# A change to a kernel

A Trainium2 kernel in raw Bass. Each change is traced through the code before it is run; then its result is given, and at the end why.

## The inputs

From the reference program:

~~~python
D_MODEL = 1024
BATCH = 1
SEQ = 1024
DEPTH = 2
CTX_LEN = 256
GRID_W = 64
N_MIXERS = 2
EPS = 1e-6
N_MOD = 6
POOL_WINDOWS = (2, 4, 8, 16)
POOL_GROUPS = 4
POOL_GROUP_DIM = D_MODEL // POOL_GROUPS
MLSTM_HEADS = 8
MLSTM_V_DIM = D_MODEL // MLSTM_HEADS
MLSTM_QK_DIM = MLSTM_V_DIM // 2
MLSTM_QK_WIDTH = MLSTM_HEADS * MLSTM_QK_DIM
MLSTM_V_WIDTH = MLSTM_HEADS * MLSTM_V_DIM
MLSTM_IN_WIDTH = 2 * MLSTM_QK_WIDTH + 2 * MLSTM_V_WIDTH + 4 * MLSTM_HEADS
MLSTM_CHUNK = 64
D_FF = ((8 * D_MODEL // 3 + 255) // 256) * 256
CONV_K = 3
N_POOL_LAYERS = (DEPTH + 1) // 2
N_MLSTM_LAYERS = DEPTH // 2
kernel_name = 'hybrid_pool_mlstm_dit_block'
_drawn_inputs = setup_inputs
def setup_inputs(seed: int = 0) -> dict:
    key = jax.random.key(seed)
    ks = jax.random.split(key, 20)
    nrm = jax.random.normal
    f32 = jnp.float32
    b_gate = jnp.concatenate([0.1 * nrm(ks[10], (N_MLSTM_LAYERS, 2 * MLSTM_HEADS), f32),
                              3.0 + 0.5 * nrm(ks[11], (N_MLSTM_LAYERS, 2 * MLSTM_HEADS), f32)], axis=-1)
    return {
        'x': nrm(ks[0], (BATCH, SEQ, D_MODEL), f32),
        'c': nrm(ks[1], (BATCH, D_MODEL), f32),
        'ctx': nrm(ks[2], (BATCH, CTX_LEN, D_MODEL), f32),
        'c_ctx': nrm(ks[3], (D_MODEL,), f32),
        'mod_w': nrm(ks[4], (DEPTH, D_MODEL, N_MOD * D_MODEL), f32) * D_MODEL ** -0.5,
        'mod_b': 0.02 * nrm(ks[5], (DEPTH, N_MOD * D_MODEL), f32),
        'norm_g': 1.0 + 0.05 * nrm(ks[6], (DEPTH, 4, D_MODEL), f32),
        'pool_w': nrm(ks[7], (N_POOL_LAYERS, POOL_GROUPS, POOL_GROUP_DIM, POOL_GROUP_DIM), f32) * POOL_GROUP_DIM ** -0.5,
        'pool_scale': 1.0 + 0.05 * nrm(ks[8], (N_POOL_LAYERS, D_MODEL), f32),
        'mlstm_w_in': nrm(ks[9], (N_MLSTM_LAYERS, D_MODEL, MLSTM_IN_WIDTH), f32) * D_MODEL ** -0.5,
        'mlstm_b_gate': b_gate,
        'mlstm_conv_w': nrm(ks[12], (N_MLSTM_LAYERS, CONV_K, CONV_K, 1, 2 * MLSTM_QK_WIDTH), f32) / CONV_K,
        'mlstm_conv_b': 0.02 * nrm(ks[13], (N_MLSTM_LAYERS, 2 * MLSTM_QK_WIDTH), f32),
        'mlstm_w_out': nrm(ks[14], (N_MLSTM_LAYERS, MLSTM_V_WIDTH, D_MODEL), f32) * MLSTM_V_WIDTH ** -0.5,
        'ffn_w_in': nrm(ks[15], (DEPTH, D_MODEL, 2 * D_FF), f32) * D_MODEL ** -0.5,
        'ffn_conv_w': nrm(ks[16], (DEPTH, CONV_K, CONV_K, 1, D_FF), f32) / CONV_K,
        'ffn_conv_b': 0.02 * nrm(ks[17], (DEPTH, D_FF), f32),
        'ffn_w_out': nrm(ks[18], (DEPTH, D_FF, D_MODEL), f32) * D_FF ** -0.5,
    }
def setup_inputs(seed=0):
    import zlib
    import numpy as np
    out = dict(_drawn_inputs(seed))
    spreads = {}
    factors = {'ctx': 2.817, 'mlstm_conv_b': 5.006, 'ffn_conv_b': 5.22}
    for name, (base, spread) in spreads.items():
        noise = np.random.default_rng([zlib.crc32(name.encode()), seed]).standard_normal(out[name].shape)
        drawn = base * np.exp(spread * noise) if base else spread * noise
        out[name] = jnp.asarray(drawn.astype(out[name].dtype))
    for name, factor in factors.items():
        out[name] = (out[name] * factor).astype(out[name].dtype)
    return out
~~~

## The kernel

This version passes the check below. Parts that the changes do not touch are left out, as marked.

~~~python
from contextlib import ExitStack
import numpy as np
import concourse.bass as bass
from concourse import mybir
F32 = mybir.dt.float32
F32R = mybir.dt.float32r
ALU = mybir.AluOpType
ACT = mybir.ActivationFunctionType
P = 128
D = 1024
KT = D // P
TX = 1024
TC = 256
GRID = {"x": (16, 64), "c": (1, 256)}
TOK = {"x": TX, "c": TC}
# ... lines 16 to 18 left out
CH = 128
# ... lines 20 to 22 left out
PAD = 8
WT = 3072
CREDIT = 2
# ... lines 26 to 28 left out
PM_MODB, PM_G, PM_PS, PM_MCV, PM_GB, PM_EPS = 0, 96, 160, 168, 248, 249
# ... lines 30 to 32 left out
        self.index, self.stream, self.layer = index, stream, layer
        self.T = TOK[stream]
        self.R, self.W = GRID[stream]
        self.chunks = max(1, self.T // 512)
        self.cw = self.T // self.chunks
        self.j0 = index * FT
        self.k0 = k0
        self.y0 = y0
        self.tap0 = tap0
        self.taps = taps_of(stream)
# ... lines 43 to 54 left out
def build(nc, a):
    with ExitStack() as ctx:
        sems = {}
        def sem(name):
            if name not in sems:
                sems[name] = ctx.enter_context(nc.semaphore(name))
            return sems[name]
        base = (nc.sbuf_base + 63) // 64 * 64
        def at(name, offset, shape, dt=F32):
            return nc.alloc_sbuf_tensor_at(name, shape, dt, offset=base + offset)
        H_HI, H_LO, Y_AT, RAW, W_HI, W_LO, WORK = 0, 32768, 65536, 98304, 122880, 147456, 172032
        SMALL = WORK + 32768
        hx_hi = at("hx_hi", H_HI, [P, KT, TX], F32R)
        hx_lo = at("hx_lo", H_LO, [P, KT, TX], F32R)
        y_x = at("y_x", Y_AT, [P, KT, TX])
# ... lines 70 to 74 left out
        y_c = at("y_c", H_LO + 16384, [P, KT, TC])
        res_c = at("res_c", H_LO + 24576, [P, KT, TC])
        raw = at("raw", RAW, [P, 2, WT])
        w_hi = at("w_hi", W_HI, [P, 2, WT], F32R)
        w_lo = at("w_lo", W_LO, [P, 2, WT], F32R)
        modw = at("modw", RAW, [P, 4, 2048])
        in_c = at("in_c", W_HI + 8192, [P, KT, TC])
        mix_in_c = at("mix_in_c", W_HI + 16384, [P, KT, TC])
        mix_out_c = at("mix_out_c", W_LO, [P, KT, TC])
        pool_w = at("pool_w", W_LO + 8192, [P, 4, 2, 256])
        inv_x = at("inv_x", W_LO + 16384, [P, 4, 64])
        inv_c = at("inv_c", W_LO + 16384 + 1024, [P, 4, 256])
        modrow = at("modrow", W_LO + 21504, [P, 512])
        acc = at("acc", WORK, [P, TX])
        prod = at("prod", WORK + 4096, [P, TX])
        a_hi = at("a_hi", WORK + 8192, [P, 2, TX], F32R)
        a_lo = at("a_lo", WORK + 16384, [P, 2, TX], F32R)
        sq = at("sq", WORK, [P, 2, TX])
# ... lines 93 to 99 stand in the diff
        mc_hi = at("mc_hi", WORK + 8192, [P, KT, TC], F32R)
        mc_lo = at("mc_lo", WORK + 16384, [P, KT, TC], F32R)
        k_c = at("k_c", WORK + 24576, [P, 4, TC])
        stage = at("stage", WORK + 28672, [P, 2, 384])
        NT = NCH * CH
        gates = at("gates", WORK, [P, NT])
        gtmp = at("gtmp", WORK + 5120, [P, NT])
        logf = at("logf", WORK + 10240, [P, NT])
        gcum = at("gcum", WORK + 15360, [P, NT])
# ... lines 109 to 126 left out
        masks = at("masks", WORK + 12288, [P, 2, CH])
# ... lines 128 to 131 left out
        def little(name, shape, dt=F32):
            t = at(name, small[0], shape, dt)
            small[0] += (4 * int(np.prod(shape[1:])) + 31) // 32 * 32
            return t
        prm = little("prm", [P, N_PRM])
        fcv = little("fcv", [P, 2 * FT, 10])
        modt = little("modt", [P, 2, 96])
        der = little("der", [P, 2, 2, 4, KT])
# ... lines 140 to 146 stand in the diff
        def scratch(name, shape):
            return nc.dram_tensor(name, shape, F32, kind="Internal").ap()
        x_scr = scratch("x_scr", (2, P, KT, TX))
        xc_scr = scratch("xc_scr", (P, KT, TC))
        hc_scr = scratch("hc_scr", (P, KT, TC))
        v_scr = scratch("v_scr", (NCH, P, 1024))
        o_scr = scratch("o_scr", (8, P, 1024))
        row_scr = scratch("row_scr", (2, 64, NT))
        al_scr = scratch("al_scr", (64, NCH))
        def bank(b0, T):
# ... lines 157 to 165 stand in the diff
            c0 = layer * 48 + sec * 8
            return modt[:, 0 if s == "x" else 1, c0:c0 + 8]
        def derived(layer, which, s, d):
            return der[:, layer, 0 if s == "x" else 1, which, d:d + 1]
        def shift(layer, which, s, d):
            c0 = layer * 48 + 24 * which + d
            return modt[:, 0 if s == "x" else 1, c0:c0 + 1]
        def prmc(c):
            return prm[:, c:c + 1]
        norms = {}
        for n, key in enumerate(["c_in", "x_in", "c_mix", "c_pre2", "x_mix", "x_pre2", "x_ffn0",
                                 "c_ffn", "c_pre1", "x_pre1", "x_mlstm", "x_pre2b", "x_out"]):
            norms[key] = n
        posts = {k: n for n, k in enumerate(["c_mix", "x_mix", "x_ffn0", "c_ffn", "x_mlstm", "x_out"])}
        pres = {k: n for n, k in enumerate(["c_pre2", "x_pre2", "c_pre1", "x_pre1", "x_pre2b"])}
        splits = {k: n for n, k in enumerate(["x_pre2", "c_pre1", "x_pre1", "x_pre2b"])}
# ... lines 182 to 195 left out
        for t in range(8):
# ... lines 197 to 200 left out
            for n in range(NCH):
                cw = w if n >= 2 else max(0, min(16, 3 * t + 3) - m0) * P
# ... lines 203 to 223 left out
        def _(sp):
# ... lines 225 to 234 left out
                sp.wait_ge(sem("lo_in"), K + 1)
# ... lines 236 to 249 left out
            sp.wait_ge(sem("w_in_used"), FT + CREDIT)
            sp.wait_ge(sem("x_out"), 16 * KT)
# ... lines 252 to 256 left out
            sp.wait_ge(sem("xc_out"), 16 * KT)
            sp.dma_start(res_c[:], xc_scr).then_inc(sem("resc_in"), 16)
            for t in range(12):
                K = K_MIN + t
                tile(K, a["mlstm_w"][t], K % 2)
                if K == K_GATE:
                    sp.wait_ge(sem("rows_ready"), 3)
                    for n, src in enumerate((gr, ga)):
                        sp.dma_start(row_scr[n], src[0:64, :]).then_inc(sem("rows_out"), 16)
                    sp.dma_start(al_scr, gend[0:64, 3, :]).then_inc(sem("rows_out"), 16)
                    sp.wait_ge(sem("rows_out"), 48)
                    for dr in range(2):
                        for par in range(2):
                            src = al_scr[32 * dr + par:32 * dr + 8:2, :]
# ... lines 271 to 277 left out
                    for u, (dr, n) in enumerate(units):
# ... lines 279 to 282 left out
                        if n >= 2:
                            for par in range(2):
                                rows = slice(32 * dr + par, 32 * dr + 8, 2)
                                src = row_scr[0, rows, n * CH:n * CH + CH]
                                sp.dma_start(dmat[:, u % 2, 4 * par:4 * par + 4, :],
                                             src.unsqueeze(0).broadcast_to([P, 4, CH])).then_inc(sem(f"row_in{u % 2}"), 16)
                                src = row_scr[1, rows, n * CH:n * CH + CH]
                                sp.dma_start(qa[64 * par:64 * par + 64, u % 2],
                                             src.unsqueeze(0).broadcast_to([64, 4, CH])).then_inc(sem(f"row_in{u % 2}"), 16)
# ... lines 292 to 298 left out
            sp.wait_ge(sem("x_out"), 32 * KT)
            sp.dma_start(res_x[:], x_scr[1]).then_inc(sem("res_in"), 16)
            the_rest(p2)
            sp.wait_ge(sem("w_in_used"), 3 * FT + CREDIT)
            sp.wait_ge(sem("x_out"), 48 * KT)
            sp.dma_start(res_x[:], x_scr[0]).then_inc(sem("res_in"), 16)
            for d in range(KT):
                sp.wait_ge(sem("post_done"), 8 * posts["x_out"] + d + 1)
                sp.dma_start(a["out"][:, d, :], y_x[:, d, :]).then_inc(sem("out_done"), 16)
            sp.wait_ge(sem("out_done"), 16 * KT)
        @block.tensor
        def _(pe):
            def triple(out, whi, wlo, hhi, hlo, first, last):
                pe.matmul(out, whi, hhi, start=first, stop=False)
# ... lines 313 to 328 stand in the diff
                    pe.wait_ge(sem(f"modw_in{q % 4}"), 16 * (q // 4 + 1))
                    for g in range(4):
                        mm = pe.matmul(ps[32 * g:32 * g + 32, 0, :], c_pad[:, k, :], modw[:, q % 4, 512 * g:512 * g + 512],
                                       start=(k == 0), stop=(k == KT - 1), tile_position=(0, 32 * g))
                    mm.then_inc(sem("modw_used"), 1)
                pe.wait_ge(sem("modrow_ready"), r + 1)
                if r >= 1:
                    pe.wait_ge(sem("mod_done"), r)
                for b in range(4):
                    mm = pe.transpose(ps[:, 2, P * b:P * b + P], modrow[:, P * b:P * b + P], ident[:])
                mm.then_inc(sem("modcol_ready"), 1)
            def mixer(s, first):
# ... lines 341 to 346 stand in the diff
                        pe.wait_ge(sem("mix_in_ready"), first + 2 * g + 2)
                    if first + d >= 2:
# ... lines 349 to 371 stand in the diff
                                            h_hi[:, k, cs], h_lo[:, k, cs], k == 0, k == KT - 1)
                        mm.then_inc(sem("g_done" if part == 0 else "w_in_used"), 1)
                def project_out(j, par):
                    s = (p.k0 + par) % 2
                    pe.wait_ge(sem("a_lo_ready"), j + (p.j0 + 1))
                    pe.wait_ge(sem("lo_out"), j + (p.k0 + 1 + CREDIT))
                    for d in range(KT):
                        pe.wait_ge(sem("y_added"), j * 8 + (8 * p.y0 + d + 7))
                        ws = slice(2048 + P * d, 2048 + P * d + P)
                        for c in range(p.chunks):
                            cs = slice(c * p.cw, c * p.cw + p.cw)
# ... lines 383 to 389 stand in the diff
                    project_in(i * 2 + 2, 0)
                    project_out(i * 2 + 1, 1)
                project_in(FT - 1, 1)
                project_out(FT - 2, 0)
# ... lines 394 to 399 stand in the diff
            for r in range(3):
                mod_round(r)
            mixer("c", 0)
            norm("c_mix", TC)
            norm("c_pre2", TC)
            mod_round(3)
            mixer("x", KT)
            norm("x_mix", TX)
            mod_round(4)
            norm("x_pre2", TX)
            mod_round(5)
            p0, p1, p2 = PASSES
            ffn(p0, hx_hi, hx_lo, 8 * splits["x_pre2"])
# ... lines 413 to 416 left out
            norm("c_pre1", TC)
            norm("x_pre1", TX)
            pe.wait_ge(sem("pre_lo"), 8 * splits["c_pre1"] + 8)
            e = 0
            for t in range(8):
                K = K_MIN + t
                s = K % 2
                pe.wait_ge(sem("lo_in"), K + 1 + CREDIT)
                pe.wait_ge(sem("lo_out"), K + 1 + CREDIT)
# ... lines 426 to 438 stand in the diff
                    mm.then_inc(sem("qk_done"), 1)
                    if m >= 4:
                        if m >= 5:
                            pe.wait_ge(sem("kctap_done"), 2 * (m - 4))
                        for k in range(KT):
                            mm = triple(ps[:, 4, 0:TC], wcol(0, k, m, 1), wcol(1, k, m, 1), mc_hi[:, k, :], mc_lo[:, k, :],
                                        k == 0, k == KT - 1)
                        mm.then_inc(sem("kc_done"), 1)
                while e < len(evacs) and evacs[e][0] == t:
# ... lines 448 to 450 left out
                    hi, lo, t0 = (hx_hi, hx_lo, (n - 2) * CH) if n >= 2 else (mc_hi, mc_lo, n * CH)
                    out = ps[:, 5 + e % 3, 0:w]
                    for k in range(KT):
                        pe.matmul(out, hi[:, k, t0:t0 + CH], wcol(0, k, m0, w // P), start=(k == 0), stop=False)
                        pe.matmul(out, hi[:, k, t0:t0 + CH], wcol(1, k, m0, w // P), start=False, stop=False)
                        mm = pe.matmul(out, lo[:, k, t0:t0 + CH], wcol(0, k, m0, w // P), start=False, stop=(k == KT - 1))
                    mm.then_inc(sem("vo_done"), 1)
                    e += 1
            K, s = K_GATE, K_GATE % 2
            pe.wait_ge(sem("lo_in"), K + 1 + CREDIT)
            pe.wait_ge(sem("qtap_done"), 8 * 8)
            for part, (T, hi, lo) in enumerate(((512, hx_hi, hx_lo), (512, hx_hi, hx_lo), (TC, mc_hi, mc_lo))):
                t0 = 512 if part == 1 else 0
                for k in range(KT):
                    mm = triple(ps[:, part, 0:T], w_hi[:, s, P * k:P * k + P], w_lo[:, s, P * k:P * k + P],
                                hi[:, k, t0:t0 + T], lo[:, k, t0:t0 + T], k == 0, k == KT - 1)
            mm.then_inc(sem("gates_done"), 1)
            pe.wait_ge(sem("gates_ready"), 2)
            for n in range(NCH):
                for i, src in enumerate((gc_, gw, gem)):
                    b = 3 * n + i
                    mm = pe.transpose(ps[:, 4 + b // 8, 64 * (b % 8):64 * (b % 8) + 64], src[0:64, n * CH:n * CH + CH], ident[0:64, 0:64])
            mm.then_inc(sem("gcols_done"), 1)
            def k_tile(n, pair):
                return k_x[:, pair, (n - 2) * CH:(n - 1) * CH] if n >= 2 else k_c[:, pair, n * CH:(n + 1) * CH]
            def front(u):
# ... lines 477 to 481 left out
                for pair in range(4):
                    mm = pe.transpose(ps[:, 5, P * pair:P * pair + P], k_tile(n, pair), ident[:])
                mm.then_inc(sem("kt_done"), 1)
                if n >= 2:
# ... lines 486 to 491 left out
                    for pair in range(4):
                        for par in range(2):
                            r = slice(64 * par, 64 * par + 64)
                            t = slice((n - 2) * CH, (n - 1) * CH)
                            mm = pe.matmul(ps[:, par, P * pair:P * pair + P], k_x[r, pair, t], q_x[r, pair, t],
                                           start=True, stop=True)
                    mm.then_inc(sem("s_done"), 1)
            def back(u):
                dr, n = units[u]
                pe.wait_ge(sem(f"v_in{u % 2}"), 16 * (u // 2 + 1))
                if n >= 2:
# ... lines 503 to 508 left out
                    for h in range(HEADS):
                        pair, par = h // 2, h % 2
                        out = ps[:, 2 + h // 3, (P + 1) * (h % 3):(P + 1) * (h % 3 + 1)]
                        pe.matmul(out, dmat[:, u % 2, 4 * par + pair, :], vch[:, u % 2, h, :], start=True, stop=False)
                        mm = pe.matmul(out, qa[:, u % 2, pair, :], state[:, dr, h, :], start=False, stop=True)
# ... lines 514 to 517 left out
                for h in range(HEADS):
                    pair, par = h // 2, h % 2
                    out = ps[64 * par:64 * par + 64, 6 + pair // 3, (P + 1) * (pair % 3):(P + 1) * (pair % 3 + 1)]
                    mm = pe.matmul(out, kw[:, u % 2, 64 * h:64 * h + 64], vch[:, u % 2, h, :], start=True, stop=True)
                mm.then_inc(sem("unit_done"), 1)
            def turn(u):
# ... lines 524 to 530 left out
                for h in range(HEADS):
                    mm = pe.transpose(ps[:, h // 4, P * (h % 4):P * (h % 4) + P], tmp[:, i % 2, P * h:P * h + P], ident[:])
                mm.then_inc(sem("turned"), 1)
# ... lines 534 to 542 left out
            for t in range(3):
# ... lines 544 to 546 left out
                pe.wait_ge(sem("lo_in"), K + 1 + CREDIT)
                pe.wait_ge(sem("lo_out"), K + 1 + CREDIT)
                for d in range(KT):
                    pe.wait_ge(sem("y_added"), 8 * (2 * FT + t) + d + 7)
                    for c in range(2):
                        for k in ks:
                            ws = slice(1024 * (k - 3 * t) + P * d, 1024 * (k - 3 * t) + P * d + P)
                            gh, gl = g_hi[:, 4 * c:4 * c + 4, k, :], g_lo[:, 4 * c:4 * c + 4, k, :]
                            mm = triple(ps[:, 4 + 2 * (d % 2) + c, :], w_hi[:, s, ws], w_lo[:, s, ws], gh, gl,
                                        k == ks[0], k == ks[-1])
                    mm.then_inc(sem("mo_part"), 1)
# ... lines 558 to 562 left out
        def _(act):
            own = [0]
            def chain(ins):
                own[0] += 1
                ins.then_inc(sem("act_own"), 1)
            def own_done():
                act.wait_ge(sem("act_own"), own[0])
            def norm(key, T, src, ready):
                N = norms[key]
                for k in range(KT):
                    ready(k)
# ... lines 574 to 580 stand in the diff
                if r >= 1:
                    act.wait_ge(sem("modcol_ready"), r)
                act.activation(modrow[:], ps[:, 0, :], ACT.Copy).then_inc(sem("modrow_ready"), 1)
                act.wait_ge(sem("modcol_ready"), r + 1)
                view = ps[:, 2, :].rearrange("p (b g x) -> p g b x", b=4, g=4)
                for s in range(2):
                    ins = act.activation(modt[:, s, 16 * r:16 * r + 16].rearrange("p (g b) -> p g b", b=4),
                                         view[:, :, :, s], ACT.Copy)
                ins.then_inc(sem("mod_done"), 1)
            def mixer(s, first):
                T = TOK[s]
                src, dst = (mix_in_x, mix_out_x) if s == "x" else (mix_in_c, mix_out_c)
                act.wait_ge(sem("derived"), 1)
                for k in range(KT):
                    act.wait_ge(sem("pooled"), first + k + 1)
# ... lines 596 to 602 stand in the diff
                norm(f"{s}_mix", TOK[s], lambda k: dst[:, k, :], lambda k: act.wait_ge(sem("mix_out_ready"), first + k + 1))
            def norm_pre(key, s, src, post, dst=None, counter=None):
                def ready(k):
                    act.wait_ge(sem("post_done"), 8 * post + k + 1)
                    if dst is not None:
                        act.dma_start(dst[:, k, :], src[:, k, :]).then_inc(sem(counter), 16)
                norm(key, TOK[s], lambda k: src[:, k, :], ready)
            def pre_hi(key, s, layer, which, src, dst):
                n = pres[key]
                for k in range(KT):
                    act.wait_ge(sem("pre_t"), 8 * n + k + 1)
                    act.activation(dst[:, k, :], src[:, k, :], ACT.Identity, bias=shift(layer, which, s, k))\
                        .then_inc(sem("pre_hi"), 1)
            def hi_in(turn, used, slot):
                act.wait_ge(sem(f"raw_in{slot}"), turn)
                act.wait_ge(sem("w_in_used"), used)
                act.activation(w_hi[:, slot, 0:2048], raw[:, slot, 0:2048], ACT.Copy).then_inc(sem("hi_done"), 1)
            def hi_out(used, slot):
                act.wait_ge(sem("w_out_used"), used)
                act.activation(w_hi[:, slot, 2048:WT], raw[:, slot, 2048:WT], ACT.Copy).then_inc(sem("hi_done"), 1)
            def hi_tile(K):
# ... lines 624 to 627 left out
                act.activation(w_hi[:, slot, 0:2048], raw[:, slot, 0:2048], ACT.Copy).then_inc(sem("hi_done"), 1)
                act.activation(w_hi[:, slot, 2048:WT], raw[:, slot, 2048:WT], ACT.Copy).then_inc(sem("hi_done"), 1)
            def ffn(p):
                def tile(j, par, last=False):
                    act.wait_ge(sem("g_done"), j + (p.j0 + 1))
                    if not (isinstance(j, int) and j + p.j0 == 0):
                        act.wait_ge(sem("a_done"), j + p.j0)
# ... lines 635 to 642 left out
                    act.wait_ge(sem("tap_done"), j * len(p.taps) + (p.tap0 + len(p.taps)))
                    act.activation(acc[:, 0:p.T], acc[:, 0:p.T], ACT.Silu).then_inc(sem("silu_done"), 1)
                    act.wait_ge(sem("a_done"), j + (p.j0 + 1))
                    act.wait_ge(sem("w_out_used"), j + (p.j0 + 1))
                    act.activation(a_hi[:, par, 0:p.T], prod[:, 0:p.T], ACT.Copy).then_inc(sem("a_hi_ready"), 1)
# ... lines 648 to 658 left out
            norm("c_in", TC, lambda k: in_c[:, k, :], lambda k: act.wait_ge(sem("ctx_in"), 16))
# ... lines 660 to 666 left out
                act.wait_ge(sem("pre_t"), k + 1)
                act.activation(mix_in_c[:, k, :], in_c[:, k, :], ACT.Identity, bias=shift(0, 1, "c", k)).then_inc(sem("pre_hi"), 1)
            act.wait_ge(sem("pre_hi"), 8)
# ... lines 670 to 683 left out
            act.wait_ge(sem("w_in_used"), FT + CREDIT)
# ... lines 685 to 694 left out
            for t in range(8):
                hi_tile(K_MIN + t + 1)
                for m in range(3 * t, min(3 * t + 3, 8)):
                    cv = prm[:, PM_MCV + 10 * m:PM_MCV + 10 * m + 10]
                    dst = q_x[:, m, :] if m < 4 else k_x[:, m - 4, :]
                    act.wait_ge(sem("qk_done"), m + 1)
# ... lines 701 to 708 left out
                    act.wait_ge(sem("qtap_done"), 8 * (m + 1))
                    if m == 0:
                        act.wait_ge(sem("pre_lo"), 8 * splits["x_pre1"] + 8)
# ... lines 712 to 750 left out
            act.activation(gtmp[f, :], gtmp[f, :], ACT.Ln, bias=1.0).then_inc(sem("softplus"), 1)
# ... lines 752 to 754 left out
            act.activation(gem[r64, :], gmax[r64, :], ACT.Exp, scale=-1.0).then_inc(sem("gates_ready"), 1)
# ... lines 756 to 759 left out
            for b in range(4):
                w = min(512, 64 * 3 * NCH - 512 * b)
                act.activation(flat[:, 512 * b:512 * b + w], ps[:, 4 + b, 0:w], ACT.Copy).then_inc(sem("cols_ready"), 1)
            def turned(u):
                if u in sec_index:
                    i, c = sec_index[u], units[u][1] - 2
                    act.wait_ge(sem("turned"), i + 1)
                    act.activation(g_hi[:, c, :, :].rearrange("p h t -> p (h t)"), bank(0, 1024), ACT.Copy).then_inc(sem("ghi_ready"), 1)
# ... lines 768 to 781 left out
            norm("x_mlstm", TX, lambda k: y_x[:, k, :], lambda k: act.wait_ge(sem("y_added"), 8 * (2 * FT + 3) + k + 1))
            norm_pre("x_pre2b", "x", y_x, posts["x_mlstm"], x_scr[0], "x_out")
            pre_hi("x_pre2b", "x", 1, 1, y_x, hx_hi)
            ffn(p2)
            norm("x_out", TX, lambda k: y_x[:, k, :], lambda k: act.wait_ge(sem("y_added"), 8 * (p2.y0 + FT) + k + 1))
        @block.vector
        def _(dve):
            own = [0]
            def chain(ins):
                own[0] += 1
                ins.then_inc(sem("dve_own"), 1)
            def own_done():
                dve.wait_ge(sem("dve_own"), own[0])
# ... lines 795 to 803 stand in the diff
                Wp = W + 2 * PAD
                r = norm(f"{s}_in", T)
                z = zpad[:, 0:R * Wp].rearrange("p (r w) -> p r w", w=Wp)
                bufs = [b[:, 0:R * Wp].rearrange("p (r w) -> p r w", w=Wp) for b in (sum_a, sum_b)]
                inv = inv_x if s == "x" else inv_c
                chain(dve.memset(zpad[:], 0.0))
                for k in range(KT):
                    own_done()
                    chain(dve.tensor_tensor(z[:, :, PAD:PAD + W], grid(src[:, k, :], s), grid(r, s), ALU.mult))
                    own_done()
# ... lines 814 to 816 left out
                    for lv in range(levels):
                        lo, hi = PAD - reach[lv], PAD + W + reach[lv]
# ... lines 819 to 831 left out
            def derive(layer):
                dve.wait_ge(sem("mod_done"), 3 * (layer + 1))
                lc = slice(48 * layer, 48 * layer + 48)
                for s in range(2):
                    chain(dve.tensor_tensor(modt[:, s, lc], modt[:, s, lc], prm[:, PM_MODB + 48 * layer:PM_MODB + 48 * layer + 48], ALU.add))
                own_done()
                for s in ("x", "c"):
                    for i, sec in enumerate((1, 2, 4, 5)):
                        g = prm[:, PM_G + 32 * layer + 8 * i:PM_G + 32 * layer + 8 * i + 8]
                        out = der[:, layer, 0 if s == "x" else 1, i, :]
                        if i % 2 == 0:
                            ins = dve.scalar_tensor_tensor(out, mod(layer, sec, s), 1.0, g, ALU.add, ALU.mult)
                        else:
                            ins = dve.tensor_tensor(out, mod(layer, sec, s), g, ALU.mult)
                ins.then_inc(sem("derived"), 1)
# ... lines 847 to 872 stand in the diff
                    .then_inc(sem("lo_out"), 1)
            def lo_tile(K):
                lo_out(2 * K + 2, K % 2)
            def ffn(p, y):
                NTAP = len(p.taps)
                def conv(j, par):
                    s = (p.k0 + par) % 2
                    lo_out(j * 2 + (2 * p.k0 + 2), s)
                    cv = fcv[:, j + p.layer * FT, :]
                    g, ac = grid(bank(0, p.T), p.stream), grid(acc[:, 0:p.T], p.stream)
                    dve.wait_ge(sem("acc_ready"), j + (p.j0 + 1))
                    for i, (r, c) in enumerate(p.taps):
                        out, src = tap_views(ac, g, r, c, p.R, p.W)
                        if i:
                            dve.wait_ge(sem("tap_done"), j * NTAP + (p.tap0 + i))
                        t = tap_index(r, c)
                        dve.scalar_tensor_tensor(out, src, cv[:, t:t + 1], out, ALU.mult, ALU.add).then_inc(sem("tap_done"), 1)
                def gate(j):
                    dve.wait_ge(sem("silu_done"), j + (p.j0 + 1))
                    dve.wait_ge(sem("w_in_used"), j + (p.j0 + 1 + CREDIT))
                    if not (isinstance(j, int) and j + p.j0 == 0):
                        dve.wait_ge(sem("a_lo_ready"), j + p.j0)
                    dve.tensor_tensor(prod[:, 0:p.T], acc[:, 0:p.T], bank(2, p.T), ALU.mult).then_inc(sem("a_done"), 1)
                def add(j, par):
                    for d in range(KT):
                        if d < 7:
                            dve.wait_ge(sem("y_part"), j * 7 + (7 * p.j0 + d + 1))
                        else:
                            dve.wait_ge(sem("w_out_used"), j + (p.j0 + 1 + CREDIT))
                        dve.wait_ge(sem("y_added"), j * 8 + (8 * p.y0 + d + 1))
                        dve.tensor_tensor(y[:, d, :], y[:, d, :], bank(4 + 2 * (d % 2), p.T), ALU.add).then_inc(sem("y_added"), 1)
# ... lines 904 to 906 left out
                with dve.Fori(0, FT // 2 - 1) as i:
                    conv(i * 2 + 1, 1)
                    add(i * 2, 0)
                    gate(i * 2 + 1)
                    conv(i * 2 + 2, 0)
                    add(i * 2 + 1, 1)
                    gate(i * 2 + 2)
                conv(FT - 1, 1)
                add(FT - 2, 0)
                gate(FT - 1)
                add(FT - 1, 1)
            p0, p1, p2 = PASSES
# ... lines 919 to 944 stand in the diff
                for m in range(3 * t, min(3 * t + 3, 8)):
                    cv = prm[:, PM_MCV + 10 * m:PM_MCV + 10 * m + 10]
                    dve.wait_ge(sem("qacc_ready"), m + 1)
                    for i, (r, c) in enumerate(taps_of("x")):
                        out, src = tap_views(grid(acc[:], "x"), grid(bank(2 * (m % 2), TX), "x"), r, c, *GRID["x"])
                        if i:
                            dve.wait_ge(sem("qtap_done"), 8 * m + i)
                        tt = tap_index(r, c)
                        dve.scalar_tensor_tensor(out, src, cv[:, tt:tt + 1], out, ALU.mult, ALU.add).then_inc(sem("qtap_done"), 1)
                    if m >= 4:
                        dve.wait_ge(sem("kcacc_ready"), m - 3)
                        for i, (r, c) in enumerate(taps_of("c")):
                            out, src = tap_views(grid(acc_c[:], "c"), grid(ps[:, 4, 0:TC], "c"), r, c, *GRID["c"])
# ... lines 958 to 960 left out
                            dve.scalar_tensor_tensor(out, src, cv[:, tt:tt + 1], out, ALU.mult, ALU.add).then_inc(sem("kctap_done"), 1)
# ... lines 962 to 965 left out
            dve.wait_ge(sem("lo_out"), K_GATE + 1 + CREDIT)
# ... lines 967 to 996 left out
            dve.tensor_tensor(gr[r64, :], gcum[r64, :], gmax[r64, :], ALU.subtract).then_inc(sem("rows_ready"), 1)
# ... lines 998 to 1001 left out
            def chunks(t_):
# ... lines 1003 to 1034 left out
            def back(u):
                dr, n = units[u]
                if n >= 2:
# ... lines 1038 to 1052 left out
                    if u in sec_index:
# ... lines 1054 to 1056 left out
                        dst = tmp[:, si % 2, :]
                    else:
                        dst = hs[:, n - 2, :]
                    dst = dst.rearrange("p (h v) -> p h v", v=P)
# ... lines 1061 to 1068 left out
                for h in range(HEADS):
                    pair, par = h // 2, h % 2
# ... lines 1071 to 1074 left out
            def turned(u):
                if u in sec_index:
                    i, c = sec_index[u], units[u][1] - 2
                    dve.wait_ge(sem("ghi_ready"), i + 1)
                    dve.tensor_tensor(g_lo[:, c].rearrange("p h t -> p (h t)"), bank(0, 1024),
                                      g_hi[:, c].rearrange("p h t -> p (h t)").bitcast(F32), ALU.subtract).then_inc(sem("glo_ready"), 1)
# ... lines 1081 to 1087 left out
            turned(len(units) - 1)
            for t in range(3):
                lo_tile(K_MOUT + t)
                for d in range(KT):
                    dve.wait_ge(sem("mo_part"), 8 * t + d + 1)
                    dve.wait_ge(sem("y_added"), 8 * (2 * FT + t) + d + 1)
                    b_ = bank(4 + 2 * (d % 2), TX)
# ... lines 1095 to 1102 stand in the diff
        def _(pool):
            def lo_in(count, slot):
                pool.wait_ge(sem("hi_done"), count)
                pool.tensor_tensor(w_lo[:, slot, 0:2048], raw[:, slot, 0:2048], w_hi[:, slot, 0:2048].bitcast(F32), ALU.subtract)\
                    .then_inc(sem("lo_in"), 1)
            def lo_tile(K):
                lo_in(2 * K + 1, K % 2)
            def ffn(p):
                def tile(j, par, last=False):
                    if not last:
                        lo_in(j * 2 + (2 * p.k0 + 3), (p.k0 + par + 1) % 2)
                    pool.wait_ge(sem("a_hi_ready"), j + (p.j0 + 1))
# ... lines 1115 to 1126 left out
            clear(p0, y_x, lambda: pool.wait_ge(sem("pre_lo"), 8))
            ffn(p0)
            lo_tile(p1.k0)
            for k in range(KT):
                pool.wait_ge(sem("hc_hi"), k + 1)
                pool.tensor_tensor(hc_lo[:, k, :], res_c[:, k, :], hc_hi[:, k, :].bitcast(F32), ALU.subtract).then_inc(sem("hc_split"), 1)
# ... lines 1133 to 1136 left out
            for u, (dr, n) in enumerate(units):
# ... lines 1138 to 1146 left out
                for v in ([u - 1] if u < len(units) - 1 else [u - 1, u]):
                    if v in sec_index:
# ... lines 1149 to 1151 left out
                        pool.tensor_tensor(tmp[:, i % 2, :], tmp[:, i % 2, :], hs[:, c, :], ALU.add).then_inc(sem("both"), 1)
                        pool.wait_ge(sem("both"), i + 1)
                        pool.wait_ge(sem("o_in"), 16 * (i + 1))
                        pool.tensor_tensor(tmp[:, i % 2, :], tmp[:, i % 2, :], och[:], ALU.mult).then_inc(sem("gated"), 1)
# ... lines 1156 to 1158 left out
            clear(p2, y_x, lambda: pool.wait_ge(sem("pre_lo"), 8 * splits["x_pre2b"] + 8))
# ... lines 1160 to 1169 left out
        both = np.concatenate([np.asarray(w).reshape(9, -1), np.asarray(b)[None]], 0)
# ... lines 1171 to 1194 left out
    tiles = list(wm[:, :WT].reshape(KT, P, 8, 384).transpose(2, 1, 0, 3).reshape(8, P, WT))
# ... lines 1196 to 1214 left out
~~~

## The check

Each version is built for the chip and then run in the instruction-level simulator with its race detector on. The run must end, and the outputs must be finite and agree with the reference within bounds. A version can fail by a data race, a semaphore race, a deadlock, NaN or inf, wrong values, a read of memory that it has not written, or a refusal by the build. The simulator fills memory that was never written with NaN and refuses most reads of bytes that still belong to an earlier tile.

## Change 1, to the kernel above

~~~diff
--- before.py
+++ after.py
@@ -93,7 +93,7 @@
         zpad = at("zpad", WORK + 8192, [P, 1280])
         sum_a = at("sum_a", WORK + 13312, [P, 1280])
         sum_b = at("sum_b", WORK + 18432, [P, 1280])
-        rstd = [at("rstd0", WORK + 24576, [P, TX]), at("rstd1", WORK + 28672, [P, TX])]
+        rstd = [at("rstd0", WORK + 24576, [P, TX // 4]), at("rstd1", WORK + 25600, [P, TX // 4])]
         q_x = at("q_x", Y_AT, [P, 4, TX])
         k_x = at("k_x", Y_AT + 16384, [P, 4, TX])
         acc_c = at("acc_c", WORK + 4096, [P, TC])
@@ -140,7 +140,8 @@
         c_in = little("c_in", [P, KT, 2])
         c_pad = little("c_pad", [P, KT, 32])
         ident = little("ident", [P, P])
-        ones = little("ones", [P, P])
+        ones = little("ones", [P, 32])
+        pick = little("pick", [P, 4, P])
         dens = little("dens", [P, 3, HEADS])
         assert base + small[0] <= nc.SBUF_PARTITION_SIZE_BYTES
         ps = ctx.enter_context(nc.psum_tensor("ps", [P, 8, 512], F32))
@@ -157,9 +158,7 @@
             v = ps[:, b0:b0 + 2, :].rearrange("p b n -> p (b n)")
             return v[:, 0:T]
         def ssq(T):
-            return ps[:, 1:4:2, :] if T == TX else ps[:, 1, 0:T]
-        def halves(ap, T):
-            return ap.rearrange("p (b n) -> p b n", n=512) if T == TX else ap
+            return ps[:, 1, 0:T // 4]
         def grid(ap, s):
             return ap.rearrange("p (r w) -> p r w", w=GRID[s][1])
         def mod(layer, sec, s):
@@ -313,16 +312,19 @@
                 pe.matmul(out, whi, hlo, start=False, stop=False)
                 return pe.matmul(out, wlo, hhi, start=False, stop=last)
             def norm(key, T):
-                N = norms[key]
+                N, w = norms[key], T // 4
                 if N >= 1:
                     pe.wait_ge(sem("std_ready"), N)
                 for k in range(KT):
                     pe.wait_ge(sem("sq_ready"), 8 * N + k + 1)
-                    for c in range(max(1, T // 512)):
-                        w = min(512, T)
-                        mm = pe.matmul(ps[:, 1 + 2 * c, 0:w], ones[:], sq[:, k % 2, c * w:c * w + w],
-                                       start=(k == 0), stop=(k == KT - 1), skip_group_check=True)
+                    for g in range(4):
+                        mm = pe.matmul(ps[32 * g:32 * g + 32, 1, 0:w], ones[:], sq[:, k % 2, g * w:g * w + w],
+                                       start=(k == 0), stop=(k == KT - 1), tile_position=(0, 32 * g))
                     mm.then_inc(sem("sq_used"), 1)
+                pe.wait_ge(sem("rstd_ready"), N + 1)
+                for g in range(4):
+                    mm = pe.matmul(bank(6, T)[:, g * w:g * w + w], pick[:, g, :], rstd[N % 2][:, 0:w], start=True, stop=True)
+                mm.then_inc(sem("r_ready"), 1)
             def mod_round(r):
                 for k in range(KT):
                     q = KT * r + k
@@ -341,6 +343,7 @@
                 T = TOK[s]
                 src = mix_in_x if s == "x" else mix_in_c
                 w = min(512, T)
+                span = T // w
                 for d in range(KT):
                     g, mo = d // 2, d % 2
                     if mo == 0:
@@ -349,23 +352,37 @@
                         pe.wait_ge(sem("mix_out_ready"), first + d - 1)
                     for c in range(max(1, T // 512)):
                         for ki in range(2):
-                            mm = pe.matmul(ps[:, 4 + 2 * (d % 2) + c, 0:w], pool_w[:, g, ki, P * mo:P * mo + P],
+                            mm = pe.matmul(ps[:, 4 + span * (d % 2) + c, 0:w], pool_w[:, g, ki, P * mo:P * mo + P],
                                            src[:, 2 * g + ki, c * w:c * w + w], start=(ki == 0), stop=(ki == 1))
                     mm.then_inc(sem("mix_done"), 1)
             def ffn(p, h_hi, h_lo, pre_base):
-                def project_in(j, par, first=False):
+                def project_first():
+                    s = p.k0 % 2
+                    pe.wait_ge(sem("lo_in"), p.k0 + 1 + CREDIT)
+                    if p.tap0:
+                        pe.wait_ge(sem("tap_done"), p.tap0)
+                        pe.wait_ge(sem("a_done"), p.j0)
+                    for k in range(KT):
+                        if pre_base is not None:
+                            pe.wait_ge(sem("pre_lo"), pre_base + k + 1)
+                        for part in range(2):
+                            for c in range(p.chunks):
+                                cs = slice(c * p.cw, c * p.cw + p.cw)
+                                ws = slice(1024 * part + P * k, 1024 * part + P * k + P)
+                                mm = triple(ps[:, 2 * part + c, 0:p.cw], w_hi[:, s, ws], w_lo[:, s, ws],
+                                            h_hi[:, k, cs], h_lo[:, k, cs], k == 0, k == KT - 1)
+                            if k == KT - 1:
+                                mm.then_inc(sem("g_done" if part == 0 else "w_in_used"), 1)
+                def project_in(j, par):
                     s = (p.k0 + par) % 2
                     pe.wait_ge(sem("lo_in"), j + (p.k0 + 1 + CREDIT))
                     for part in range(2):
                         if part == 0:
-                            if not (first and p.tap0 == 0):
-                                pe.wait_ge(sem("tap_done"), j * len(p.taps) + p.tap0)
-                        elif not (first and p.j0 == 0):
+                            pe.wait_ge(sem("tap_done"), j * len(p.taps) + p.tap0)
+                        else:
                             pe.wait_ge(sem("a_done"), j + p.j0)
                         for c in range(p.chunks):
                             for k in range(KT):
-                                if first and part == 0 and c == 0 and pre_base is not None:
-                                    pe.wait_ge(sem("pre_lo"), pre_base + k + 1)
                                 cs = slice(c * p.cw, c * p.cw + p.cw)
                                 ws = slice(1024 * part + P * k, 1024 * part + P * k + P)
                                 mm = triple(ps[:, 2 * part + c, 0:p.cw], w_hi[:, s, ws], w_lo[:, s, ws],
@@ -383,7 +400,7 @@
                             mm = triple(ps[:, 4 + 2 * (d % 2) + c, 0:p.cw], w_hi[:, s, ws], w_lo[:, s, ws],
                                         a_hi[:, par, cs], a_lo[:, par, cs], True, True)
                         mm.then_inc(sem("y_part" if d < 7 else "w_out_used"), 1)
-                project_in(0, 0, True)
+                project_first()
                 with pe.Fori(0, FT // 2 - 1) as i:
                     project_in(i * 2 + 1, 1)
                     project_out(i * 2, 0)
@@ -394,6 +411,7 @@
                 project_out(FT - 1, 1)
             pe.wait_ge(sem("const_in"), 7 * 16)
             pe.wait_ge(sem("ones_ready"), 1)
+            pe.wait_ge(sem("pick_ready"), 4)
             pe.wait_ge(sem("cpad_ready"), 1)
             norm("c_in", TC)
             norm("x_in", TX)
@@ -426,13 +444,20 @@
                 def wcol(part, k, m0, n):
                     c0 = 384 * k + P * (m0 - 3 * t)
                     return (w_hi if part == 0 else w_lo)[:, s, c0:c0 + P * n]
-                for m in range(3 * t, min(3 * t + 3, 8)):
-                    if m >= 2:
-                        pe.wait_ge(sem("qtap_done"), 8 * (m - 1))
+                if t == 0:
+                    for k in range(KT):
+                        pe.wait_ge(sem("pre_lo"), 8 * splits["x_pre1"] + k + 1)
+                        for m in range(2):
+                            for c in range(2):
+                                mm = triple(ps[:, 2 * m + c, :], wcol(0, k, m, 1), wcol(1, k, m, 1),
+                                            hx_hi[:, k, 512 * c:512 * c + 512], hx_lo[:, k, 512 * c:512 * c + 512],
+                                            k == 0, k == KT - 1)
+                            if k == KT - 1:
+                                mm.then_inc(sem("qk_done"), 1)
+                for m in range(max(2, 3 * t), min(3 * t + 3, 8)):
+                    pe.wait_ge(sem("qtap_done"), 8 * (m - 1))
                     for c in range(2):
                         for k in range(KT):
-                            if m == 0 and c == 0:
-                                pe.wait_ge(sem("pre_lo"), 8 * splits["x_pre1"] + k + 1)
                             mm = triple(ps[:, 2 * (m % 2) + c, :], wcol(0, k, m, 1), wcol(1, k, m, 1),
                                         hx_hi[:, k, 512 * c:512 * c + 512], hx_lo[:, k, 512 * c:512 * c + 512],
                                         k == 0, k == KT - 1)
@@ -574,7 +599,7 @@
                     act.wait_ge(sem("sq_used"), 8 * N + k + 1)
                     act.activation(sq[:, k % 2, 0:T], src(k), ACT.Square).then_inc(sem("sq_ready"), 1)
                 act.wait_ge(sem("sq_used"), 8 * N + 8 + CREDIT)
-                act.activation(halves(rstd[N % 2][:, 0:T], T), ssq(T), ACT.Sqrt, bias=prmc(PM_EPS), scale=1.0 / D)\
+                act.activation(rstd[N % 2][:, 0:T // 4], ssq(T), ACT.Sqrt, bias=prmc(PM_EPS), scale=1.0 / D)\
                     .then_inc(sem("std_ready"), 1)
             def mod_round(r):
                 act.wait_ge(sem("modw_used"), KT * (r + 1))
@@ -596,7 +621,7 @@
                     act.activation(src[:, k, :], src[:, k, :], ACT.Copy, scale=derived(0, 0, s, k)).then_inc(sem("mix_in_ready"), 1)
                 for d in range(KT):
                     act.wait_ge(sem("mix_done"), first + d + 1)
-                    act.activation(dst[:, d, :], bank(4 + 2 * (d % 2), T), ACT.Copy, scale=prmc(PM_PS + d))\
+                    act.activation(dst[:, d, :], bank(4 + max(1, T // 512) * (d % 2), T), ACT.Copy, scale=prmc(PM_PS + d))\
                         .then_inc(sem("mix_out_ready"), 1)
             def norm_mix(s, first):
                 dst = mix_out_x if s == "x" else mix_out_c
@@ -795,9 +820,9 @@
             def norm(key, T):
                 N = norms[key]
                 dve.wait_ge(sem("std_ready"), N + 1)
-                chain(dve.reciprocal(rstd[N % 2][:, 0:T], rstd[N % 2][:, 0:T]))
-                own_done()
-                return rstd[N % 2][:, 0:T]
+                dve.reciprocal(rstd[N % 2][:, 0:T // 4], rstd[N % 2][:, 0:T // 4]).then_inc(sem("rstd_ready"), 1)
+                dve.wait_ge(sem("r_ready"), N + 1)
+                return bank(6, T)
             def pool(s, src, dst):
                 T = TOK[s]
                 R, W = GRID[s]
@@ -847,26 +872,27 @@
                 dve.wait_ge(sem("derived"), layer + 1)
             def post(key, s, layer, which, y, x, out, ready=None):
                 r = norm(key, TOK[s])
-                for d in range(KT):
-                    chain(dve.scalar_tensor_tensor(y[:, d, :], y[:, d, :], derived(layer, which, s, d), r, ALU.mult, ALU.mult))
-                if ready is not None:
-                    ready()
-                for d in range(KT):
-                    dve.wait_ge(sem("dve_own"), own[0] - KT + 1 + d)
-                    dve.tensor_tensor(out[:, d, :], y[:, d, :], x[:, d, :], ALU.add).then_inc(sem("post_done"), 1)
-            def pre_t(key, s, layer, which, src, stored=None):
+                for d in range(KT + 1):
+                    if d < KT:
+                        chain(dve.scalar_tensor_tensor(y[:, d, :], y[:, d, :], derived(layer, which, s, d), r, ALU.mult, ALU.mult))
+                    if d >= 1:
+                        if d == 1 and ready is not None:
+                            ready()
+                        dve.wait_ge(sem("dve_own"), own[0] - (1 if d < KT else 0))
+                        dve.tensor_tensor(out[:, d - 1, :], y[:, d - 1, :], x[:, d - 1, :], ALU.add).then_inc(sem("post_done"), 1)
+            def pre(key, s, layer, which, src, hi=None, lo=None, stored=None):
+                n = pres[key]
                 r = norm(key, TOK[s])
                 if stored is not None:
                     dve.wait_ge(sem(stored[0]), stored[1])
-                for d in range(KT):
-                    dve.scalar_tensor_tensor(src[:, d, :], src[:, d, :], derived(layer, which, s, d), r, ALU.mult, ALU.mult)\
-                        .then_inc(sem("pre_t"), 1)
-            def pre_lo(key, s, layer, which, src, hi, lo):
-                n = pres[key]
-                for d in range(KT):
-                    dve.wait_ge(sem("pre_hi"), 8 * n + d + 1)
-                    dve.scalar_tensor_tensor(lo[:, d, :], src[:, d, :], shift(layer, which, s, d), hi[:, d, :].bitcast(F32),
-                                             ALU.add, ALU.subtract).then_inc(sem("pre_lo"), 1)
+                for d in range(KT + 1):
+                    if d < KT:
+                        dve.scalar_tensor_tensor(src[:, d, :], src[:, d, :], derived(layer, which, s, d), r, ALU.mult, ALU.mult)\
+                            .then_inc(sem("pre_t"), 1)
+                    if d >= 1 and lo is not None:
+                        dve.wait_ge(sem("pre_hi"), 8 * n + d)
+                        dve.scalar_tensor_tensor(lo[:, d - 1, :], src[:, d - 1, :], shift(layer, which // 2, s, d - 1),
+                                                 hi[:, d - 1, :].bitcast(F32), ALU.add, ALU.subtract).then_inc(sem("pre_lo"), 1)
             def lo_out(count, slot):
                 dve.wait_ge(sem("hi_done"), count)
                 dve.tensor_tensor(w_lo[:, slot, 2048:WT], raw[:, slot, 2048:WT], w_hi[:, slot, 2048:WT].bitcast(F32), ALU.subtract)\
@@ -919,26 +945,27 @@
             for name, n in (("sq_used", 2), ("w_in_used", 2), ("w_out_used", 2), ("lo_in", 2), ("lo_out", 2), ("y_added", 8)):
                 dve.sem_inc(sem(name), n)
             dve.memset(ones[:], 1.0).then_inc(sem("ones_ready"), 1)
+            chain(dve.memset(pick[:], 0.0))
+            own_done()
+            for g in range(4):
+                dve.memset(pick[32 * g:32 * g + 1, g, :], 1.0).then_inc(sem("pick_ready"), 1)
             dve.memset(c_pad[:], 0.0).then_inc(sem("cpad_zero"), 1)
             dve.wait_ge(sem("const_in"), 7 * 16)
             pool("c", in_c, mix_in_c)
             pool("x", y_x, mix_in_x)
             derive(0)
             post("c_mix", "c", 0, 1, mix_out_c, in_c, in_c)
-            pre_t("c_pre2", "c", 0, 2, in_c, ("xc_out", 16 * KT))
+            pre("c_pre2", "c", 0, 2, in_c, stored=("xc_out", 16 * KT))
             post("x_mix", "x", 0, 1, mix_out_x, y_x, y_x)
-            pre_t("x_pre2", "x", 0, 2, y_x, ("x_out", 16 * KT))
-            pre_lo("x_pre2", "x", 0, 1, y_x, hx_hi, hx_lo)
+            pre("x_pre2", "x", 0, 2, y_x, hx_hi, hx_lo, ("x_out", 16 * KT))
             ffn(p0, y_x)
             post("x_ffn0", "x", 0, 3, y_x, res_x, y_x, lambda: dve.wait_ge(sem("res_in"), 16))
             derive(1)
             ffn(p1, y_c)
             post("c_ffn", "c", 0, 3, y_c, res_c, y_c, lambda: dve.wait_ge(sem("resc_in"), 16))
-            pre_t("c_pre1", "c", 1, 0, y_c)
-            pre_lo("c_pre1", "c", 1, 0, y_c, mc_hi, mc_lo)
-            pre_t("x_pre1", "x", 1, 0, y_x, ("x_out", 32 * KT))
+            pre("c_pre1", "c", 1, 0, y_c, mc_hi, mc_lo)
             dve.wait_ge(sem("pre_lo"), 8 * splits["c_pre1"] + 8)
-            pre_lo("x_pre1", "x", 1, 0, y_x, hx_hi, hx_lo)
+            pre("x_pre1", "x", 1, 0, y_x, hx_hi, hx_lo, ("x_out", 32 * KT))
             lo_tile(K_MIN)
             for t in range(8):
                 lo_tile(K_MIN + t + 1)
@@ -1095,8 +1122,7 @@
                     ins = dve.tensor_copy(y_x[:, d, :], b_) if t == 0 else dve.tensor_tensor(y_x[:, d, :], y_x[:, d, :], b_, ALU.add)
                     ins.then_inc(sem("y_added"), 1)
             post("x_mlstm", "x", 1, 1, y_x, res_x, y_x, lambda: dve.wait_ge(sem("res_in"), 32))
-            pre_t("x_pre2b", "x", 1, 2, y_x, ("x_out", 48 * KT))
-            pre_lo("x_pre2b", "x", 1, 1, y_x, hx_hi, hx_lo)
+            pre("x_pre2b", "x", 1, 2, y_x, hx_hi, hx_lo, ("x_out", 48 * KT))
             ffn(p2, y_x)
             post("x_out", "x", 1, 3, y_x, res_x, y_x, lambda: dve.wait_ge(sem("res_in"), 48))
         @block.gpsimd
~~~

### Trace

1. Hunks in order.
 - `rstd0`/`rstd1` shrink to [P,256], at WORK+24576 and WORK+25600.
 - `ones` becomes [P,32]; `pick` [P,4,P] is new.
 - `ssq` is bank 1, `T//4` columns; `halves` goes.
 - PE `norm`: four column tiles in bank 1, then a broadcast into banks 6 and 7, with `rstd_ready` and `r_ready`.
 - PE and ACT `mixer`: stream c moves from banks 4/6 to 4/5.
 - `project_first`: k outermost over banks 0-3; `project_in` loses `first`.
 - PE waits `pick_ready` 4. mLSTM t=0 has k outermost for m=0,1.
 - ACT Sqrt and DVE `norm` are quarter width; r is read from PSUM.
 - `post` and `pre` are software-pipelined; the DVE main sequence follows.

2. Space. The growth is 2048 for `pick` less 384 for `ones`, 1664 bytes. `SMALL` = 172032+32768 = 204800. D_FF = 2816, so FT = 22. The small tensors: `prm` 1024 (with N_PRM 250, as PM_EPS=249 suggests), `fcv` 1760, `modt` 768, `der` 512, `c_in` 64, `c_pad` 1024, `ident` 512, `ones` 128, `pick` 2048, `dens` 96, together 7936. The end is 212736, if `small[0]` starts at SMALL (lines 128 to 131 are left out). The Trainium skill's SBUF page gives about 208 KiB usable, 212992, so 256 bytes remain for whatever `base` adds beyond the scratch. The fit is tight but not shown to fail.

3. Ssq values. For T=1024, w=256: group g writes `ps[32*g:32*g+32, 1, 0:256]` from sq columns 256g to 256g+255. For T=256, w=64. Could `start` of one group clear another? The Trainium skill's PSUM page makes the zero region bank × written quadrant, and the four outputs lie in different quadrants, so each accumulation over k=0..7 is separate. The operand form matches `tile_position=(0, 32 * g)`: output partition 32g, contraction over 128 rows. All 128 rows of bank 1 are written before Sqrt reads them.

4. Broadcast values. `pick[32*g, g, :]` is 1, all else 0, so the output is `rstd[32g, n]` in columns g*w+n: token g*w+n, correct. For T=1024, g=0,1 fall in bank 6 and g=2,3 in bank 7; no output crosses a bank. Each is a single start/stop matmul in its own columns, so cleared bits do no harm. No uninitialised row reaches it: Sqrt and reciprocal cover all partitions. Pick's zero memset is chained and `own_done` precedes the four one-row memsets, which start at partitions 0, 32, 64, 96; PE waits for 4.

5. The rstd handshake. ACT `std_ready` N+1, DVE reciprocal `rstd_ready` N+1, PE `r_ready` N+1. Could ACT overwrite `rstd[N % 2]` while PE still reads norm N-2? ACT waits `sq_used` 8N+10; PE issues those matmuls after the N-2 broadcast, and the Trainium skill states that MATMULs complete in program order. Closed. The next ssq in bank 1 waits `std_ready` N.

6. Rstd placement. rstd1 now lies inside `k_c` (WORK+24576 to 28672). N=9 (`x_pre1`) is its last use before `k_c`. The context-key path runs from `kc_done` and DVE taps, which DVE issues after `r_ready` 10, so PE's read is over. `sq`, `a_lo`, `mc_lo`, `sum_b` all end at or below WORK+24576.

7. Who else touches banks 6 and 7 while DVE reads r?
 - `x_in`: r is read through `pool("x")` while PE runs mod rounds in banks 0 and 2; mixer c comes later, behind ACT's wait for `derived` 1. Mixer c has span 1, hence banks 4 and 5; ACT uses `max(1, T // 512)` = 1, the same. No meeting.
 - Mixer x has span 2. d=0 writes banks 4 and 5 after `mix_out_ready` 7, although c's d=7 in bank 5 needs 8. Is that a race? `norm("c_mix")` stands between, and its sq for k=7 waits `mix_out_ready` 8 on ACT. Closed.
 - `c_pre2`: DVE's reads of r in bank 6 against mixer x d=1. Mixer x waits `mix_in_ready`; ACT's printed loop waits `pre_t` to 8 and then `act.wait_ge(sem("pre_hi"), 8)`. ACT's mixer x call is left out. PE's `mod_round(3)` precedes mixer x and needs ACT's round 3; the seven unseen lines 660 to 666 are filled by norm x_in, three rounds, mixer c, norm_mix, norm_pre and the loop head. The x mixer thus fits after the loop, with all r reads complete.

8. Remaining r lifetimes. A new broadcast needs the next reciprocal. In `post`, iteration d=8 waits the whole `dve_own` before the last add, so every r read is complete. In `pre` with `lo`, the last wait is `pre_hi` 8n+8, which needs all eight `pre_t`. FFN writes banks 4-7 in `project_out` only after `a_lo_ready`, which follows DVE's conv and gate after `pre`. In mLSTM, banks 4 to 7 follow t=0's wait for `pre_lo` 24. The `x_mlstm` broadcast follows all `y_added`.

9. Legality of reading r. `scalar_tensor_tensor` has src in SBUF and r in PSUM, one PSUM tensor; the pool product likewise. The skill's limit of one PSUM tensor input is kept.

10. Deadlock. PE now blocks on DVE at each norm. N=1: DVE must finish `pool("c")`, whose printed lines need only norm c_in (814 to 816 and 819 to 831 left out). N=2: DVE passes `pool("x")` and `derive(0)`, needing `mod_done` 3; PE ran rounds 0-2 before. N=3: `post("c_mix")` has r_ready 3. N=4: `pre("c_pre2")` needs `xc_out`, issued by ACT in `norm_pre`. N=5: after `post` x_mix; round 4 is not needed by it. N=6 to 8 follow the passes. N=9: DVE's `pre` c_pre1 waits `pre_hi` 8n+d; if ACT squares x first, PE already has `rstd_ready` 9 and serves it, so no cycle either way. N=10 to 12 follow in line.

11. `project_first`. k=0 opens four accumulations in banks 0-3, one per bank; k=7 closes them and increments `g_done` then `w_in_used`, once each as before. Banks 2 and 3 are now written at once. For p1 and p2 `a_done` j0 is waited first. For p0, ACT's read of bank 2 in round 5 must be over: PE waits `lo_in` 3, which needs ACT's first `hi_tile`; that converts a tile whose buffers overlap `modw`, so it belongs after round 5 on ACT, though the call itself is left out. For j≥1, `project_in` waits are unchanged.

12. mLSTM t=0: m=0 in banks 0,1 and m=1 in 2,3; `qk_done` rises 1, 2. Then m=2 waits `qtap_done` 8. m=4 and up keep the `kc` path. Counts agree.

13. `post` and `pre` indices. At d=1, own = n+2 and the wait is n+1: product 0 is done. At d=8 the wait is n+8. In `pre`, `which // 2` gives 2→1 and 0→0, the former shift arguments. `stored` is waited before the first overwrite of src. x_pre1's writes to `hx_lo` over `y_c` stay behind the wait for c_pre1's `pre_lo`.

14. Weighing. No ordering, count or value fault was found. The riskiest new access is DVE reading r in banks 6/7 beside the mixer; ACT's wait for `derived` and its `pre_t` loop close it. The residual risk is the 256-byte margin of step 2. The forecast is a pass.

Verdict before the run: it passes the check (chance of passing: 80 in 100).

### Result

The version passed the check.

## Why change 1 passed

A near version failed with a data race:

~~~text
PsumBankConflict: PSUM bank conflict (core 0): PE WRITE(ps) and the earlier PE WRITE(ps) both use PSUM bank 6, partitions 0-31, and nothing orders them: the earlier instruction is PE instruction #33 and engine PE is only synchronized with PE instructions through #32. PSUM collision: two Tensor Engine matmuls from different row tiles (stationary operands at SBUF partitions 0 and 32, tiling mode 32x128) write the same PSUM bank quadrant (partitions 0-127 and 0-127) without ordering. The PE array runs different row tiles of one tiling mode concurrently; on trn2 this is NRT error 1004 (PSUM_COLLISION) at 4 or more fp32 columns per matmul and silently wrong sums at 1-2 columns.
[cut]
~~~

From that version to this one:

~~~diff
--- before.py
+++ after.py
@@ -141,5 +141,6 @@
         c_pad = little("c_pad", [P, KT, 32])
         ident = little("ident", [P, P])
-        ones = little("ones", [P, P])
+        ones = little("ones", [P, 32])
+        pick = little("pick", [P, 4, P])
         dens = little("dens", [P, 3, HEADS])
         assert base + small[0] <= nc.SBUF_PARTITION_SIZE_BYTES
@@ -318,11 +319,10 @@
                     pe.wait_ge(sem("sq_ready"), 8 * N + k + 1)
                     for g in range(4):
-                        mm = pe.matmul(ps[32 * g:32 * g + 32, 1, 0:w], ones[:, 0:32], sq[:, k % 2, g * w:g * w + w],
+                        mm = pe.matmul(ps[32 * g:32 * g + 32, 1, 0:w], ones[:], sq[:, k % 2, g * w:g * w + w],
                                        start=(k == 0), stop=(k == KT - 1), tile_position=(0, 32 * g))
                     mm.then_inc(sem("sq_used"), 1)
                 pe.wait_ge(sem("rstd_ready"), N + 1)
                 for g in range(4):
-                    mm = pe.matmul(bank(6, T)[:, g * w:g * w + w], ones[32 * g:32 * g + 1, :],
-                                   rstd[N % 2][32 * g:32 * g + 1, 0:w], start=True, stop=True, tile_position=(32 * g, 0))
+                    mm = pe.matmul(bank(6, T)[:, g * w:g * w + w], pick[:, g, :], rstd[N % 2][:, 0:w], start=True, stop=True)
                 mm.then_inc(sem("r_ready"), 1)
             def mod_round(r):
@@ -412,4 +412,5 @@
             pe.wait_ge(sem("const_in"), 7 * 16)
             pe.wait_ge(sem("ones_ready"), 1)
+            pe.wait_ge(sem("pick_ready"), 4)
             pe.wait_ge(sem("cpad_ready"), 1)
             norm("c_in", TC)
@@ -945,4 +946,8 @@
                 dve.sem_inc(sem(name), n)
             dve.memset(ones[:], 1.0).then_inc(sem("ones_ready"), 1)
+            chain(dve.memset(pick[:], 0.0))
+            own_done()
+            for g in range(4):
+                dve.memset(pick[32 * g:32 * g + 1, g, :], 1.0).then_inc(sem("pick_ready"), 1)
             dve.memset(c_pad[:], 0.0).then_inc(sem("cpad_zero"), 1)
             dve.wait_ge(sem("const_in"), 7 * 16)
~~~

The riskiest place is the broadcast in PE `norm`. Four matmuls write adjacent columns of `bank(6, T)` with no wait between them: all four in bank 6 for T=256, two each in banks 6 and 7 for T=1024.

The near version took a one-row stationary operand, `ones[32 * g:32 * g + 1, :]`, with `tile_position=(32 * g, 0)`. Each g was a different row tile. The message names bank 6, stationary partitions 0 and 32 and mode 32x128, so the pair is likely g=0 and g=1 of `c_in`, the first norm. Disjoint columns do not help: the PSUM page says different row tiles may not write one bank × quadrant at once, and software must order them. The message states the same rule.

Here `pick[:, g, :]` and `rstd[N % 2][:, 0:w]` span all 128 partitions. Every broadcast therefore uses the full array, and program order on the Tensor Engine is enough. `pick` holds 1.0 only in row 32g, so the full contraction still selects that group's values. The zero memset, `own_done()`, the four row memsets and `pe.wait_ge(sem("pick_ready"), 4)` supply its bytes.

The four ssq matmuls in bank 1 use `tile_position=(0, 32 * g)`: column tiles in different quadrants, which the page allows. The simulator pass settles nothing about the chip.

The trace in hindsight. The forecast was right. Step 4 came nearest to the deciding place: it checked columns, cleared bits and the zeros of `pick`, but never asked which row tiles write bank 6. Step 3 noted contraction over 128 rows only for ssq.
Step 11 is false for p1: "k=0 opens four accumulations in banks 0-3". Stream c has `chunks` = max(1, 256 // 512) = 1, so it opens two, in banks 0 and 2. The conclusion stands.
Step 2's sum recounts to 7936 and 212736; its base rested on left-out lines, and the pass settles that the space fits. Step 7 guessed the contents of lines 660 to 666 and the place of ACT's x mixer call, and step 11 the place of the first `hi_tile`; the run found no race there.

To carry over. When small matmuls are packed by tile position, check separately whether they differ in row tile or in column tile. Unordered writes from different row tiles of one tiling mode into one PSUM bank and quadrant collide even in disjoint columns, while a full-height operand zero outside the chosen row avoids this.
